# A change to a kernel

A Trainium2 kernel in raw Bass. Each change is traced through the code before it is run; then its result is given, and at the end why.

## The inputs

From the reference program:

~~~python
D_MODEL = 1024
BATCH = 1
SEQ = 512
DEPTH = 2
N_MIXERS = 2
N_MLA = (DEPTH + 1) // 2
N_HGRN = DEPTH // 2
MLA_HEADS = 8
MLA_Q_LORA = 512
MLA_KV_LORA = 256
MLA_NOPE = 128
MLA_ROPE = 64
MLA_V = 128
ROPE_BASE = 10000.0
ATTN_BLOCK = 128
HGRN_HEADS = 8
HGRN_DK = D_MODEL // HGRN_HEADS
HGRN_DV = D_MODEL // HGRN_HEADS
HGRN_CHUNK = 32
D_FF = 4 * D_MODEL
EPS = 1e-6
CHUNK = 64
Q_BLOCK = 128
A_HEADS = 8
A_LAT = 128
IDX_HEADS = 8
IDX_DIM = 64
TOPK_MAX = 256
A_Q_COLS = A_HEADS * A_LAT
A_IN_COLS = A_Q_COLS + A_LAT + IDX_HEADS * IDX_DIM + IDX_DIM + IDX_HEADS
B_HEADS = D_MODEL // 256
B_DK = D_MODEL // B_HEADS
B_DV = 2 * B_DK
B_IN_COLS = 2 * D_MODEL + 2 * (B_HEADS * B_DV)
D_FF_2 = 2816
CONV_W = 3
N_A = (DEPTH + N_MIXERS - 1) // N_MIXERS
N_B = DEPTH // N_MIXERS
_drawn_inputs = setup_inputs
def setup_inputs(seed=0):
    out = dict(first_inputs(seed))
    for name, value in second_inputs(seed + 1).items():
        if name != "x":
            out[name + "_2"] = value
    return out
def setup_inputs(seed=0):
    import zlib
    import numpy as np
    out = dict(_drawn_inputs(seed))
    spreads = {}
    factors = {'hgrn_lb_logits': 7.977,
     'norm_mix_g_2': 3.666,
     'norm_ffn_g_2': 5.184,
     'a_q_g_2': 8.0,
     'a_k_g_2': 8.0,
     'a_iq_g_2': 8.0,
     'a_ik_g_2': 8.0,
     'b_out_g_2': 8.0,
     'f_conv_b_2': 8.0}
    for name, (base, spread) in spreads.items():
        noise = np.random.default_rng([zlib.crc32(name.encode()), seed]).standard_normal(out[name].shape)
        drawn = base * np.exp(spread * noise) if base else spread * noise
        out[name] = __import__('jax').numpy.asarray(drawn.astype(out[name].dtype))
    for name, factor in factors.items():
        out[name] = (out[name] * factor).astype(out[name].dtype)
    return out
~~~

## The kernel

This version passes the check below. Parts that the changes do not touch are left out, as marked.

~~~python
from contextlib import ExitStack
import numpy as np
import concourse.bass as bass
from concourse import mybir
F32 = mybir.dt.float32
F32R = mybir.dt.float32r
I32 = mybir.dt.int32
ALU = mybir.AluOpType
ACT = mybir.ActivationFunctionType
P = 128
T = 512
TB = T // P
D = 1024
DC = D // P
# ... lines 15 to 25 left out
DSA_HEADS, DSA_LAT, IDX_HEADS, IDX_DIM = 8, 128, 8, 64
# ... lines 27 to 67 left out
    def __init__(self, sem, per=1, credit=0):
        self.sem, self.per, self.credit = sem, per, credit
    def at(self, j, i=0):
        return self.sem, i * self.per + (j + 1 + self.credit)
class Slab:
    def __init__(self, kc, units, parts):
        self.kc, self.units, self.parts = kc, units, parts
        self.loads = len(parts(0))
# ... lines 76 to 80 left out
        self.base = before.end if before else 0
# ... lines 82 to 86 left out
        self.first, at = [], 0
# ... lines 88 to 111 left out
        last = min(self.before_last, self.slabs[-1].units) if self.turns > 1 else self.before_last
# ... lines 113 to 126 left out
def program(nc, x, positions, norm_gains, mla_w_in, mla_q_norm, mla_kv_norm, mla_w_uq, mla_w_ukv, mla_w_o, hgrn_w_in,
# ... lines 128 to 130 left out
    with ExitStack() as ctx:
        def sb(name, width, dt=F32, parts=P):
# ... lines 133 to 135 left out
        def signal(name, per=1, credit=0):
            return Signal(sem(name), per, credit)
# ... lines 138 to 144 left out
        def tile(t, c, width=T):
            return t[:, bass.ds(c * width, width)]
# ... lines 147 to 150 left out
        a_hi, a_lo = sb("a_hi", DC * T, F32R), sb("a_lo", DC * T, F32R)
        g_hi, g_lo = sb("g_hi", DC * T, F32R), sb("g_lo", DC * T, F32R)
        acc = sb("acc", DC * T)
        F = sb("F", 20 * T)
# ... lines 155 to 158 left out
        ident, ones, ones_half = tab["ident"], tab["ones"], tab["ones_half"]
        inv_freq, rope_sign, eps = (tab["small"][:, k:k + 1] for k in range(3))
        zero, halves = tab["small"][:, 3:4], tab["small"][:, 4:6]
# ... lines 162 to 165 left out
        wi_tok = sb("wi_tok", TB * IDX_HEADS)
        iq_log, iq_rstd = sb("iq_log", TB * IDX_HEADS), sb("iq_rstd", TB * IDX_HEADS)
        r_log, r_square, r_col = (sb(n, TB) for n in ("r_log", "r_square", "r_col"))
# ... lines 169 to 174 left out
        tmp = [tile(F, 4), tile(F, 5)]
        psum = [ctx.enter_context(nc.psum_tensor(f"proj{b}", [P, T], F32)) for b in range(RING)]
        aux = [ctx.enter_context(nc.psum_tensor(f"aux{b}", [P, T], F32)) for b in range(4)]
        def rows(ap, width=P):
# ... lines 179 to 181 left out
        at = 0
# ... lines 183 to 223 left out
        def plain(w, k0=0, kc=DC, width=256, col=lambda i: 0):
            v = kpn(w)
            k = k0 if callable(k0) else (lambda i: k0)
            return Slab(kc, width // P, lambda i: [(0, width, v[:, bass.ds(k(i), kc), bass.ds(col(i), width)])])
        stages = []
        def stage(n, slabs):
            s = Stage(stages[-1] if stages else None, n, slabs)
            stages.append(s)
            return s
# ... lines 233 to 257 left out
        def mlp_stage(l):
            return stage(FF // D, [plain(mlp_w1[l], col=lambda i, c=c: i * D + c * 256) for c in range(4)]
                         + [plain(mlp_w2[l], k0=lambda i: i * DC, col=lambda i, c=c: c * 256) for c in range(4)])
        st_mlp = [mlp_stage(0)]
        hg_w = kpn(hgrn_w_in[0])
        st_hg = stage(HG_HEADS, [Slab(DC, 2, lambda i, a=a: [(128 * r, 128, hg_w[:, :, bass.ds(i * P + (a + r) * D, P)])
                                                            for r in range(2)]) for a in (0, 2)])
        st_hg_o = square_out(hgrn_w_o[0])
        st_mlp.append(mlp_stage(1))
        dsa_w = kpn(a_w_in_2[0])
        o1 = DSA_HEADS * DSA_LAT
# ... lines 269 to 277 stand in the diff
            up = kpn(f_w_up_2[l])
            def blocks(n, first, size):
                pairs = [Slab(DC, 2, lambda i, j=j: [(0, P, up[:, :, bass.ds(i * D + (first + j) * P, P)]),
                                                     (P, P, up[:, :, bass.ds(i * D + FF2 + (first + j) * P, P)])])
                         for j in range(size)]
                return stage(n, pairs + [plain(f_w_down_2[l], k0=lambda i: i * DC + first, kc=size,
                                               col=lambda i, c=c: c * 256) for c in range(4)])
# ... lines 285 to 288 left out
        def ret_slabs(part, h):
# ... lines 290 to 292 left out
            if part == "out":
                return [plain(b_w_out_2[0], k0=lambda i: h(i) * (RET_DV // P), kc=RET_DV // P, width=512,
                              col=lambda i, c=c: 512 * c) for c in range(2)]
# ... lines 296 to 316 left out
        sq_ready, sq_used = signal("sq_ready"), signal("sq_used")
        log_ready, rstd_ready = signal("log_ready"), signal("rstd_ready")
# ... lines 319 to 321 left out
        def log_and_exp(act):
            act.preload_act_table_set("natural_log_exp_and_others")
        class Norm:
            squares = groups_done = 0
            def __init__(self, chunks, turns=1, groups=1, matrix=ones, size=None, bank=aux[0]):
                self.chunks, self.per, self.gper = chunks, chunks * groups, groups
                self.matrix, self.bank, self.size = matrix, bank, size or chunks * P
                self.base, self.gbase = Norm.squares, Norm.groups_done
                Norm.squares += turns * self.per
                Norm.groups_done += turns * groups
            def square(self, act, src, c, g=0, i=0):
                m, n = self.base + g * self.chunks + c, len(sq)
                before = m - n + 1 if c >= n else m - c
                if before > 0:
                    act.wait_ge(sq_used.sem, i * self.per + before)
                act.activation(sq[c % n], src, ACT.Square).then_inc(sq_ready.sem, 1)
            def sum(self, pe, c, g=0, i=0):
                m = self.base + g * self.chunks + c
                if c == 0 and self.gbase + g > 0:
                    pe.wait_ge(log_ready.sem, i * self.gper + self.gbase + g)
                pe.wait_ge(sq_ready.sem, i * self.per + m + 1)
                pe.matmul(self.bank[:], self.matrix[:], sq[c % len(sq)], start=c == 0,
                          stop=c == self.chunks - 1).then_inc(sq_used.sem, 1)
            def sum_tokens(self, pe, c, column, groups):
                m, n = self.base + c, groups.shape[1]
                if c == 0:
                    pe.wait_ge(log_ready.sem, self.gbase)
                pe.wait_ge(sq_ready.sem, m + 1)
                for b in range(TB):
                    k = column(b)
                    last = pe.matmul(self.bank[:, k:k + n], sq[c % 2][:, b * P:b * P + P], groups, start=True, stop=True)
                last.then_inc(sq_used.sem, 1)
            def root(self, act, g=0, i=0, users=None, to=rstd):
                n = self.gbase + g
                if n > 0:
                    act.wait_ge(rstd_ready.sem, i * self.gper + n)
                act.wait_ge(sq_used.sem, i * self.per + self.base + (g + 1) * self.chunks)
                act.activation(log_ms, self.bank[:], ACT.Ln, bias=eps, scale=1.0 / self.size).then_inc(log_ready.sem, 1)
                act.wait_ge(log_ready.sem, i * self.gper + n + 1)
                if users is not None:
                    act.wait_ge(*users)
                act.activation(to, log_ms, ACT.Exp, scale=-0.5).then_inc(rstd_ready.sem, 1)
            def ready(self, g=0, i=0):
                return rstd_ready.sem, i * self.gper + self.gbase + g + 1
        class AddedNorm(Norm):
# ... lines 367 to 369 left out
            def square(self, act, src, c):
                n = len(self.tiles)
                if c == 0 and self.tiles is sq and self.load:
                    log_and_exp(act)
                if self.base > 0 and c == 0:
                    act.wait_ge(sq_used.sem, self.base)
                if c > n:
                    act.wait_ge(sq_used.sem, self.base + c - n)
                act.activation(self.tiles[c % n] if c else self.running, src, ACT.Square).then_inc(sq_ready.sem, 1)
                if c == self.chunks - 1 and self.tiles is not sq and self.load:
                    log_and_exp(act)
            def add(self, dve, c):
# ... lines 382 to 386 left out
            def sum(self, pe):
                if self.gbase > 0:
                    pe.wait_ge(log_ready.sem, self.gbase)
                pe.wait_ge(sq_used.sem, self.base + self.chunks - 1)
                pe.matmul(self.bank[:], ones[:], self.total, start=True, stop=True).then_inc(sq_used.sem, 1)
        class LastDirect(AddedNorm):
            def add(self, dve, c):
# ... lines 394 to 398 left out
            def sum(self, pe):
                if self.gbase > 0:
                    pe.wait_ge(log_ready.sem, self.gbase)
                pe.wait_ge(sq_used.sem, self.base + self.chunks - 2)
                pe.matmul(self.bank[:], ones[:], self.total, start=True, stop=False).then_inc(sq_used.sem, 1)
                pe.wait_ge(sq_ready.sem, self.base + self.chunks)
                pe.matmul(self.bank[:], ones[:], self.tiles[(self.chunks - 1) % len(self.tiles)], start=False,
                          stop=True).then_inc(sq_used.sem, 1)
        class PairedNorm(Norm):
# ... lines 408 to 410 left out
            def square(self, act, src, c, i):
                if c == 0:
                    act.wait_ge(sq_used.sem, i * self.per + self.base)
                if c == 3:
                    act.wait_ge(sq_used.sem, i * self.per + self.base + 1)
                act.activation(sq[c % 2] if c else self.running, src, ACT.Square).then_inc(sq_ready.sem, 1)
            def add(self, dve, c, i):
# ... lines 418 to 422 left out
            def sum(self, pe, i):
                pe.wait_ge(log_ready.sem, i * self.gper + self.gbase)
                pe.wait_ge(sq_used.sem, i * self.per + self.base + 2)
                pe.matmul(self.bank[:], ones[:], self.total, start=True, stop=False).then_inc(sq_used.sem, 1)
                pe.wait_ge(sq_ready.sem, i * self.per + self.base + 4)
                pe.matmul(self.bank[:], ones[:], sq[1], start=False, stop=True).then_inc(sq_used.sem, 1)
# ... lines 429 to 442 left out
        def open_unit(pe, st, j, i):
            pe.wait_ge(lo_split, st.done(j, i))
            if st.base + j >= RING:
                pe.wait_ge(bank_free[st.bank(j)], st.uses(j, i))
        def unit_chunk(pe, st, j, k, kc, hi, lo, k0=0):
            r = st.bank(j)
            w = slice(k * P, k * P + P)
            xh, xl = tile(hi, k0 + k), tile(lo, k0 + k)
            pe.matmul(psum[r][:], w_hi[r][:, w], xh, start=k == 0, stop=False)
            pe.matmul(psum[r][:], w_hi[r][:, w], xl, start=False, stop=False)
            last = pe.matmul(psum[r][:], w_lo[r][:, w], xh, start=False, stop=k == kc - 1)
            if k == kc - 1:
                last.then_inc(unit_done, 1)
        def unit(pe, st, j, kc, hi, lo, i=0, k0=0, ready=None):
            open_unit(pe, st, j, i)
            for k in range(kc):
                if ready:
                    pe.wait_ge(*ready(k))
                unit_chunk(pe, st, j, k, kc, hi, lo, k0)
# ... lines 462 to 487 left out
        def arrived(eng, st, j, i=0):
            eng.wait_ge(unit_done, st.done(j, i))
            return psum[st.bank(j)]
        def taken(st, j):
            return bank_free[st.bank(j)], 1
        def emptied(eng, st, j, i=0):
            eng.wait_ge(bank_free[st.bank(j)], st.uses(j, i) + 1)
# ... lines 495 to 519 left out
            def sum_in_unit(self, pe, st, j, hi, lo):
                open_unit(pe, st, j, 0)
                for k in range(DC):
                    if k == DC // 2:
                        self.norm.sum(pe)
                    unit_chunk(pe, st, j, k, DC, hi, lo)
# ... lines 526 to 536 left out
                        dve.scalar_tensor_tensor(tmp[c % 2], tile(acc, c), gain("norm", self.gain_at + c), rstd,
                                                 ALU.mult, ALU.mult).then_inc(self.scaled.sem, 1)
# ... lines 539 to 542 left out
        class Attention:
# ... lines 544 to 605 left out
            def act(self, act, i, out_hi):
                for s in range(self.n + 5):
# ... lines 608 to 612 left out
                    if s < self.n:
                        w, r = self.keys(s), slice(s % RING, s % RING + 1)
                        act.wait_ge(*self.biased.at(s, i))
                        act.activation(self.pr[s % RING][:, 0:w], self.pr[s % RING][:, 0:w], ACT.Exp,
                                       bias=(row_bias if self.row_scale else row_min)[:, r],
                                       scale=self.row_scale(s)[1] if self.row_scale else -1.0,
# ... lines 619 to 623 left out
        def causal(table, b):
            return tab[table][:, (TB - 1 - b) * P:T]
# ... lines 626 to 629 left out
        pre_mla = LateNorm("norm", 0, tile(F, 12), sq + [tmp[0]] + [tile(F, 8 + k) for k in range(4)], load=True)
# ... lines 631 to 649 left out
        class Mlp:
            def __init__(self, l):
                self.l, self.st = l, st_mlp[l]
                self.pre = LateNorm("norm", 32 * l + 16, tile(F, 8), [tile(F, 10 + k) for k in range(DC - 1)])
# ... lines 654 to 658 left out
            def pe(self, pe):
                def block(i, first):
# ... lines 661 to 666 left out
                    for m in range(DC):
                        unit(pe, self.st, DC + m, DC, g_hi, g_lo, i,
                             ready=(lambda k: self.split.low.at(k, i)) if m == 0 else None)
# ... lines 670 to 718 left out
        class OutProj:
# ... lines 720 to 728 left out
            def pe(self, pe, ready, begun=0):
                if begun:
                    pe.wait_ge(*ready(DC - 1))
# ... lines 732 to 736 left out
            def act(self, act):
                for m in range(DC):
                    bank = arrived(act, self.st, m)
                    self.post.norm.square(act, bank[:], m)
                    act.copy(tile(acc, m), bank[:]).then_inc(*taken(self.st, m))
# ... lines 742 to 749 left out
        pre_hg = LateNorm("norm", 32, tile(F, 7), [tile(F, 10 + k) for k in range(DC - 1)])
# ... lines 751 to 767 left out
        hg_u, hg_state_ready = signal("hg_u"), signal("hg_state_ready", HG_N - 1)
        hg_o, hg_y = signal("hg_o"), signal("hg_y", credit=1)
        n_hg = Norm(1, turns=HG_HEADS, bank=aux[1])
# ... lines 771 to 773 left out
        mlp.append(Mlp(1))
        pre_dsa = LateNorm("mix", 0, tile(F, 14), [tile(F, 6 + k) for k in range(DC - 1)])
        dsa_factor = tile(F, 15)
# ... lines 777 to 795 stand in the diff
        n_dq = Norm(DSA_TURN, groups=DSA_HEADS // DSA_TURN, size=DSA_LAT, bank=aux[2])
        q_ln_ready, q_rough_ready = (signal(f"q_{n}_ready", DSA_HEADS // DSA_TURN) for n in ("ln", "rough"))
        q_step = signal("q_step", 5)
        at_dsa = [Attention(DSA_TURN, 1, DSA_SCALE, [tile(F, k) for k in (10, 11, 18, 19)], sq,
                            lambda t, g=g: (q_rstds[:, g * DSA_COLS + t:g * DSA_COLS + t + 1],
                                            q_rstd_neg[:, g * DSA_COLS + t:g * DSA_COLS + t + 1]))
# ... lines 802 to 808 stand in the diff
                self.pre = LateNorm("ffn", DC * l, tile(F, 14), load=l == 1)
                self.u = [[tile(F, 6 + 2 * s + r) for r in range(2)] for s in range(2)]
                self.x = [[aux[2 * s + r][:] for r in range(2)] for s in range(2)]
                self.parts = []
                for k, (st, first, size) in enumerate(st_ffn[l]):
                    self.parts.append((st, first, size, Split(size, st.turns), shared("ffn_tap2", 2 * size, st.turns),
                                       shared("ffn_tap1", 2 * size, st.turns), shared("ffn_tap0", 2 * size, st.turns),
                                       shared("ffn_silu", size, st.turns)))
                self.last = st_ffn[l][-1]
            def h_at(self, c):
                st, _, size = self.last
# ... lines 820 to 834 left out
            def act(self, act, h_at):
                self.pre.act(act, h_at)
                l = self.l
                for st, first, size, split, tap2, tap1, tap0, silu in self.parts:
                    def block(i):
                        for j in range(size):
                            for s in range(2):
# ... lines 842 to 844 left out
                                act.activation(u, self.x[s][j % 2], ACT.Identity, bias=conv_col(l, 3, c),
                                               scale=conv_col(l, 2, c)).then_inc(tap2.sem, 1)
# ... lines 847 to 850 left out
                            act.copy(tile(g_hi, j), self.x[1][j % 2]).then_inc(split.high.sem, 1)
                    turns(act, st.turns, block)
            def dve(self, dve, then=None):
                dve.wait_ge(*self.pre.norm.ready())
# ... lines 855 to 910 left out
        def _(sp):
# ... lines 912 to 933 left out
            for b in range(TB):
                sp.wait_ge(*out_ready.at(2 * b + 1))
                sp.dma_start(out.rearrange("a t d -> (a t) d")[b * P:b * P + P, :], acc[:, b * D:b * D + D]).then_inc(stored, 16)
            sp.wait_ge(stored, 16 * TB)
# ... lines 938 to 943 stand in the diff
                        pool.wait_ge(loaded[st.slot(q)], st.loaded(q, i))
                        v = raw_view(st.slot(q), s)
                        for m in range(s.units):
                            j = st.first[q] + m
                            r = st.bank(j)
                            if st.base + j >= RING:
# ... lines 950 to 954 left out
                            nothing = zero.rearrange("p (a b) -> p a b", a=1)
# ... lines 956 to 958 left out
                                               ALU.subtract).then_inc(hi_split, 1)
                            pool.wait_ge(hi_split, st.done(j, i))
                            if n:
# ... lines 962 to 967 stand in the diff
            act.dma_start(pos_i.bitcast(I32), positions.partition_broadcast(P)).then_inc(first_in, 16)
            for k in FIRST_TABLES:
# ... lines 970 to 985 left out
            act.activation(lb[:, DC:3 * DC], lb[:, DC:3 * DC], ACT.Exp).then_inc(lb_exp.sem, 1)
# ... lines 987 to 996 left out
            def mla_heads(st, i):
                for a in range(2):
                    for j, dst in ((0, qn[2 * a]), (1, qn[2 * a + 1]), (3, kn[2 * a]), (4, vT[0]), (5, kn[2 * a + 1]), (6, vT[1])):
                        j += PAIR * a
                        bank = arrived(act, st, j)
                        act.copy(dst, bank[:]).then_inc(*taken(st, j))
                        if j in V_AFTER:
                            hh = V_AFTER[j]
                            act.wait_ge(*v_turned.at(hh, i))
                            act.copy(vtok[hh], aux[2 + hh % 2][:]).then_inc(v_ready.sem, 1)
# ... lines 1007 to 1015 left out
            def hg_gates(i):
# ... lines 1017 to 1019 left out
                act.activation(hg_logf, hg_f, ACT.Ln).then_inc(hg_logf_ready.sem, 1)
                log_and_exp(act)
                act.wait_ge(*hg_d_ready.at(0, i))
                act.activation(hg_e[0], hg_d, ACT.Exp).then_inc(hg_e_ready.sem, 1)
                act.activation(hg_e[1], hg_d, ACT.Exp, scale=-1.0).then_inc(hg_e_ready.sem, 1)
                act.activation(hg_e[2], hg_b, ACT.Exp).then_inc(hg_e_ready.sem, 1)
                act.wait_ge(*hg_d2_ready.at(0, i))
                act.activation(hg_e[3], hg_d2, ACT.Exp).then_inc(hg_e_ready.sem, 1)
            def hg_turned(i):
                act.wait_ge(*hg_v_turned.at(0, i))
                act.copy(hg_v, aux[2][:]).then_inc(hg_v_ready.sem, 1)
                act.wait_ge(*hg_k_turned.at(0, i))
                act.copy(hg_kT, aux[1][:]).then_inc(hg_kT_ready.sem, 1)
# ... lines 1033 to 1044 left out
            log_and_exp(act)
            hg_turned(HG_HEADS - 1)
            hg_normed(HG_HEADS - 1)
# ... lines 1048 to 1074 stand in the diff
                act.wait_ge(sq_used.sem, n_dq.base + (g + 1) * DSA_TURN)
                act.wait_ge(*r_factors.at(0))
                for b in range(TB):
                    last = act.activation(act_block(q_ms[:], g, b), act_block(aux[2], g, b), ACT.Identity, bias=eps,
                                          scale=r_square[:, b:b + 1])
                last.then_inc(log_ready.sem, 1)
                act.wait_ge(log_ready.sem, n_dq.gbase + g + 1)
# ... lines 1082 to 1109 stand in the diff
            ffn[0].act(act, lambda c: (bank_free[st_dsa_o.bank(c)], st_dsa_o.uses(c) + 1))
            pre_ret.act(act, ffn[0].h_at)
            def ret_head(st, i, h, last):
                for m in range(RV):
                    act.wait_ge(*ret_v_turned.at(m, h))
                    act.copy(ret_vtok.rearrange("p (b e) -> p b e", b=TB)[:, :, m * P:(m + 1) * P],
# ... lines 1116 to 1121 left out
                for m in range(RV):
                    act.wait_ge(*ret_o.at(m, h))
                    n_ret.square(act, aux[2 + m % 2][:], m, h)
                    act.copy(ret_raw[m], aux[2 + m % 2][:]).then_inc(ret_raw_ready.sem, 1)
# ... lines 1126 to 1136 left out
        def _(dve):
# ... lines 1138 to 1208 left out
            def rotate(st, j, dst, done):
                bank = arrived(dve, st, j)
                dve.tensor_tensor(tmp[0], bank[:], rope_cos, ALU.mult)
                for r in range(0, P, MLA_ROPE // 2):
                    here = slice(r, r + MLA_ROPE // 2)
                    other = r ^ (MLA_ROPE // 2)
                    last = dve.tensor_tensor(tmp[1][here, :], bank[other:other + MLA_ROPE // 2, :], rope_sin[here, :], ALU.mult)
# ... lines 1216 to 1232 left out
                at_mla.dve(dve, i, lambda t: causal("causal", t % TB), lambda hh: tile(a_lo, i * MLA_TURN + hh),
                           lambda hh: tile(a_hi, i * MLA_TURN + hh))
# ... lines 1235 to 1276 left out
            def hg_states(i):
# ... lines 1278 to 1282 left out
                for n in range(HG_N - 1):
# ... lines 1284 to 1287 left out
                    else:
                        dve.wait_ge(*hg_state_ready.at(n - 1, i))
                        last = (n + 1) * HG_CHUNK - 1
                        dve.scalar_tensor_tensor(state(n + 1), state(n), hg_dec[:, last:last + 1], u,
                                                 ALU.mult, ALU.add).then_inc(hg_state_ready.sem, 1)
            def hg_after(i):
                dve.wait_ge(*n_hg.ready(0, i))
                dve.scalar_tensor_tensor(tmp[1], aux[0][:], gain("hg_o", 0), rstd, ALU.mult, ALU.mult).then_inc(hg_y.sem, 1)
# ... lines 1296 to 1298 left out
                dve.tensor_tensor(tmp[0], tmp[1], hg_gate, ALU.mult).then_inc(s_hg.whole.sem, 1)
# ... lines 1300 to 1310 left out
            mlp[1].dve(dve, pre_dsa)
            pre_dsa.adds(dve)
            dve.wait_ge(*pre_dsa.norm.ready())
# ... lines 1314 to 1335 stand in the diff
            by_block = lambda t, g: t[:, g * DSA_COLS:(g + 1) * DSA_COLS].rearrange("p (c b) -> p c b", b=TB)
            each_head = lambda t: t.rearrange("p (c b) -> p c b", c=1).to_broadcast([P, DSA_TURN, TB])
            def q_refine(g):
# ... lines 1339 to 1344 left out
                dve.tensor_scalar(q_work[:, s], q_work[:, s], -0.5, 1.5, ALU.mult, ALU.add).then_inc(q_step.sem, 1)
# ... lines 1346 to 1350 left out
                dve.wait_ge(*q_step.at(4, g))
                dve.tensor_scalar(q_rstd_neg[:, s], q_rstds[:, s], -1.0, None, ALU.mult).then_inc(rstd_ready.sem, 1)
                dve.wait_ge(*n_dq.ready(g))
# ... lines 1354 to 1362 stand in the diff
                        q_refine(0)
                    dve.max(top8[:], score)
                    dve.drain()
                    dve.match_replace(score, top8[:], score, GONE)
                    dve.drain()
                dve.tensor_scalar(score, score, GONE / 2, NEG, ALU.is_gt, ALU.mult).then_inc(dsa_bias_ready.sem, 1)
                if b == 1:
                    dve.wait_ge(*n_key.ready())
                    dve.scalar_tensor_tensor(dsa_kT, dsa_cT, qk_gain[:], rstd, ALU.mult, ALU.mult).then_inc(key_ready.sem, 1)
# ... lines 1372 to 1377 left out
            for m in range(DC):
                bank = arrived(dve, st_dsa_o, m)
                dve.tensor_tensor(tile(hT, m), bank[:], tile(hT, m), ALU.add).then_inc(*taken(st_dsa_o, m))
# ... lines 1381 to 1384 left out
            dve.wait_ge(*pre_ret.norm.ready())
# ... lines 1386 to 1389 left out
            def ret_rotate(st, j, i, h):
                s_ret.free(dve, 0, h)
                for s, dst in ((0, ret_q), (1, ret_k)):
# ... lines 1393 to 1397 left out
                    dve.tensor_tensor(tmp[0], p1[:], ret_sin[:], ALU.mult).then_inc(ret_part.sem, 1)
                    dve.tensor_tensor(tmp[1], p0[:], ret_sin[:], ALU.mult).then_inc(*taken(st, u0))
                    dve.tensor_tensor(dst[1], p1[:], ret_cos[:], ALU.mult).then_inc(*taken(st, u1))
                    dve.wait_ge(*ret_part.at(2 * s + 1, h))
                    dve.tensor_tensor(dst[0], dst[0], tmp[0], ALU.subtract).then_inc(ret_qk_ready.sem, 1)
                    emptied(dve, st, u1, i)
                    dve.tensor_tensor(dst[1], tmp[1], dst[1], ALU.add).then_inc(ret_qk_ready.sem, 1)
# ... lines 1405 to 1467 left out
        def _(pe):
# ... lines 1469 to 1494 left out
            def mla_heads(st, i):
                for j in range(st.per):
# ... lines 1497 to 1501 left out
                    else:
                        unit(pe, st, j, MLA_KV // P, g_hi, g_lo, k0=4,
                             ready=(lambda k: s_c.low.at(4 + k)) if j == 3 else None)
# ... lines 1505 to 1513 left out
                def score(t, o, w):
# ... lines 1515 to 1594 left out
            n_hg.sum(pe, 0, 0, HG_HEADS - 2)
# ... lines 1596 to 1599 left out
            hg_output(HG_HEADS - 1)
            n_hg.sum(pe, 0, 0, HG_HEADS - 1)
            out_hg.early(pe, (3,), hg_ready)
# ... lines 1603 to 1664 stand in the diff
                if g == 0 and t == 2:
                    for q in range(DSA_HEADS - RING, DSA_HEADS):
                        emptied(pe, st_dsa, Q0 + q)
                if g == 0 and t == 3:
                    pe.wait_ge(log_ready.sem, n_dq.gbase + DSA_HEADS // DSA_TURN)
                hh, b = g * DSA_TURN + t // TB, t % TB
                return pe.matmul(o[:, 0:w], tile(acc, hh)[:, b * P:b * P + P], dsa_kT[:, 0:w], start=True, stop=True)
            for g in range(DSA_HEADS // DSA_TURN):
# ... lines 1673 to 1726 left out
            def ret_out(st, j, i, h, paired=False):
                if paired:
                    unit_pair(pe, st, j, RV, g_hi, g_lo, i, lambda k: s_ret.low.at(k, h))
                for m in range(2 if paired else 0, DC):
                    unit(pe, st, j + m, RV, g_hi, g_lo, i,
                         ready=(lambda k: s_ret.low.at(k, h)) if m == 0 else None)
# ... lines 1733 to 1770 left out
~~~

## The check

Each version is built for the chip and then run in the instruction-level simulator with its race detector on. The run must end, and the outputs must be finite and agree with the reference within bounds. A version can fail by a data race, a semaphore race, a deadlock, NaN or inf, wrong values, a read of memory that it has not written, or a refusal by the build. The simulator fills memory that was never written with NaN and refuses most reads of bytes that still belong to an earlier tile.

## Change 1, to the kernel above

~~~diff
--- before.py
+++ after.py
@@ -269,9 +269,12 @@
         o2 = o1 + DSA_LAT
         o3 = o2 + IDX_HEADS * IDX_DIM
         IDX_KW = IDX_DIM + IDX_HEADS
-        st_dsa = stage(1, [plain(a_w_in_2[0], col=lambda i, c=c: o2 + 256 * c) for c in range(2)] + [
-            Slab(DC, 2, lambda i: [(0, IDX_KW, dsa_w[:, :, o3:o3 + IDX_KW]), (IDX_KW, P - IDX_KW, dsa_w[:, :, o3:o3 + P - IDX_KW]),
-                                   (P, P, dsa_w[:, :, o1:o2])])]
+        st_dsa = stage(1, [
+            plain(a_w_in_2[0], col=lambda i: o2),
+            plain(a_w_in_2[0], width=P, col=lambda i: o2 + 2 * P),
+            Slab(DC, 1, lambda i: [(0, IDX_KW, dsa_w[:, :, o3:o3 + IDX_KW]), (IDX_KW, P - IDX_KW, dsa_w[:, :, o3:o3 + P - IDX_KW])]),
+            plain(a_w_in_2[0], width=P, col=lambda i: o2 + 3 * P),
+            plain(a_w_in_2[0], width=P, col=lambda i: o1)]
             + [plain(a_w_in_2[0], col=lambda i, c=c: 256 * c) for c in range(4)])
         st_dsa_o = square_out(a_w_out_2[0])
         def ffn_stages(l):
@@ -777,19 +780,20 @@
         idx_q, idx_k = [tile(F, 6 + c) for c in range(4)], tile(F, 10)
         idx_keys = [idx_k, tile(F, 14)]
         dsa_cT, dsa_kT, dsa_c = tile(F, 11), tile(F, 12), tile(F, 13)
-        dsa_bias = [tile(F, 14 + b) for b in range(TB)]
-        idx_rel = [tile(F, 18), tile(F, 19)]
-        wiT = tile(F, 19)
-        IK_UNIT, C_UNIT = 4, 5
-        n_iq = Norm(IDX_HEADS // 2, size=IDX_DIM, bank=aux[1])
+        dsa_bias = [None, tmp[0], tile(F, 16), tile(F, 17)]
+        idx_rel = [tile(F, 18), tile(F, 19), tile(acc, 6), tile(acc, 7)]
+        wiT = tile(F, 16)
+        IQ_UNIT, IK_UNIT, C_UNIT = (0, 1, 2, 4), 3, 5
+        r_cols, wi_cols, iq_cols = (aux[3][:, k:k + n] for k, n in ((0, TB), (32, TB * IDX_HEADS), (64, TB * IDX_HEADS)))
+        n_iq = Norm(3, size=IDX_DIM, bank=aux[3])
         n_ik = Norm(1, matrix=ones_half, size=IDX_DIM)
+        n_iq_last = Norm(1, size=IDX_DIM, bank=aux[3])
         n_key = Norm(1, bank=aux[2])
         idx_ready, key_ready = signal("idx_ready", 2), signal("key_ready")
         c_turned, c_ready = signal("c_turned"), signal("c_ready")
         wi_turned, wi_ready, wi_scaled = signal("wi_turned"), signal("wi_ready"), signal("wi_scaled")
         r_sums, r_ready, r_factors = (signal(n) for n in ("r_sums", "r_ready", "r_factors"))
-        rel_ready, rel_taken, weighted, scored = (signal(n) for n in ("rel_ready", "rel_taken", "weighted", "scored"))
-        idx_w = [tile(F, 4 * TB + k, P) for k in range(2)]
+        rel_ready, rel_taken, rel_added = (signal(n) for n in ("rel_ready", "rel_taken", "rel_added"))
         dsa_bias_ready = signal("dsa_bias_ready")
         DSA_TURN = 4
         DSA_COLS = DSA_TURN * TB
@@ -802,7 +806,7 @@
                   for g in range(DSA_HEADS // DSA_TURN)]
         REL = [(b, h) for b in range(1, TB) for h in range(IDX_HEADS)]
         Q0 = 6
-        Q_AFTER = [range(0, 1), range(1, 3), range(3, 8)]
+        REL_SPLIT = {8: 1, 9: 2, 11: 3}
         class Ffn:
             def __init__(self, l):
                 self.l = l
@@ -938,6 +942,19 @@
         @block.gpsimd
         def _(pool):
             pool.wait_ge(first_in, FIRST_IN)
+            def rel_sums(b):
+                w = (b + 1) * P
+                if b == 1:
+                    pool.wait_ge(*wi_scaled.at(0))
+                for h in range(IDX_HEADS):
+                    r = (b - 1) * IDX_HEADS + h
+                    c = b * IDX_HEADS + h
+                    pool.wait_ge(*rel_taken.at(r))
+                    if h:
+                        pool.wait_ge(*rel_added.at(r - 1))
+                    pool.scalar_tensor_tensor(dsa_bias[b][:, 0:w], idx_rel[r % 4][:, 0:w], wi_tok[:, c:c + 1],
+                                              dsa_bias[b][:, 0:w] if h else causal("admissible", b), ALU.mult,
+                                              ALU.add).then_inc(rel_added.sem, 1)
             for st in stages:
                 def split(i):
                     for q, s in enumerate(st.slabs):
@@ -962,6 +979,8 @@
                                 pool.tensor_tensor(lo[:, 0:n], src[:, 0:n], hi[:, 0:n].bitcast(F32), ALU.subtract)
                             pool.tensor_tensor(lo[:, n:], src[:, n:], hi[:, n:].bitcast(F32),
                                                ALU.subtract).then_inc(lo_split, 1)
+                            if st is st_dsa and j in REL_SPLIT:
+                                rel_sums(REL_SPLIT[j])
                 turns(pool, st.turns, split)
         @block.scalar
         def _(act):
@@ -1048,27 +1067,43 @@
             out_hg.act(act)
             mlp[1].act(act, post_hg.added.at)
             pre_dsa.act(act, mlp[1].post.added.at, dsa_factor)
-            for g in range(4):
-                emptied(act, st_dsa, g)
+            by_head = lambda t, h0, h1: t.rearrange("p (b h) -> p b h", b=TB)[:, :, h0:h1]
+            def iq_root(n, h0, h1):
+                act.wait_ge(sq_used.sem, n.base + n.chunks)
+                act.activation(by_head(iq_log[:], h0, h1), by_head(iq_cols, h0, h1), ACT.Ln, bias=eps,
+                               scale=1.0 / IDX_DIM).then_inc(log_ready.sem, 1)
+                act.wait_ge(log_ready.sem, n.gbase + 1)
+                act.activation(by_head(iq_rstd[:], h0, h1), by_head(iq_log[:], h0, h1), ACT.Exp,
+                               scale=-0.5).then_inc(rstd_ready.sem, 1)
+            def rel_relu(r):
+                w = (REL[r][0] + 1) * P
+                if r >= 4:
+                    act.wait_ge(*rel_added.at(r - 4))
+                act.wait_ge(*rel_ready.at(r))
+                act.activation(idx_rel[r % 4][:, 0:w], aux[r % 2][:, 0:w], ACT.Relu).then_inc(rel_taken.sem, 1)
+            for g in range(3):
+                emptied(act, st_dsa, IQ_UNIT[g])
                 n_iq.square(act, idx_q[g], g)
+            act.wait_ge(*r_sums.at(0))
+            act.activation(r_log[:], r_cols, ACT.Ln, bias=eps, scale=1.0 / D).then_inc(r_ready.sem, 1)
             emptied(act, st_dsa, IK_UNIT)
             n_ik.square(act, idx_k, 0)
-            act.wait_ge(*r_sums.at(0))
-            act.activation(r_log[:], aux[3][:, 0:TB], ACT.Ln, bias=eps, scale=1.0 / D).then_inc(r_ready.sem, 1)
-            act.wait_ge(sq_used.sem, n_iq.base + n_iq.chunks)
-            act.activation(iq_log[:], aux[1][:, 0:TB * IDX_HEADS], ACT.Ln, bias=eps,
-                           scale=1.0 / IDX_DIM).then_inc(log_ready.sem, 1)
-            act.wait_ge(log_ready.sem, n_iq.gbase + 1)
-            act.activation(iq_rstd[:], iq_log[:], ACT.Exp, scale=-0.5).then_inc(rstd_ready.sem, 1)
+            iq_root(n_iq, 0, 6)
             act.wait_ge(*wi_turned.at(0))
-            act.copy(wi_tok[:], aux[3][:, 0:TB * IDX_HEADS]).then_inc(wi_ready.sem, 1)
+            act.copy(wi_tok[:], wi_cols).then_inc(wi_ready.sem, 1)
             n_ik.root(act)
+            emptied(act, st_dsa, IQ_UNIT[3])
+            n_iq_last.square(act, idx_q[3], 0)
+            rel_relu(0)
+            rel_relu(1)
+            iq_root(n_iq_last, 6, 8)
+            for r in range(2, IDX_HEADS):
+                rel_relu(r)
             act.wait_ge(*r_ready.at(0))
             act.activation(r_square[:], r_log[:], ACT.Exp, scale=-1.0).then_inc(r_ready.sem, 1)
             act.activation(r_col[:], r_log[:], ACT.Exp, scale=-0.5).then_inc(r_ready.sem, 1)
             emptied(act, st_dsa, C_UNIT)
             n_key.square(act, dsa_cT, 0)
-            act.wait_ge(*wi_scaled.at(0))
             act_block = lambda t, g, b: t[:, g * DSA_COLS:(g + 1) * DSA_COLS].rearrange("p (c b) -> p c b", b=TB)[:, :, b:b + 1]
             def q_root(g):
                 s = slice(g * DSA_COLS, (g + 1) * DSA_COLS)
@@ -1082,28 +1117,30 @@
                 act.activation(q_log[:, s], q_ms[:, s], ACT.Ln).then_inc(q_ln_ready.sem, 1)
                 act.wait_ge(*q_ln_ready.at(g))
                 act.activation(q_rough[:, s], q_log[:, s], ACT.Exp, scale=-0.5).then_inc(q_rough_ready.sem, 1)
-            for r, (b, h) in enumerate(REL):
-                w = (b + 1) * P
-                if r >= 2:
-                    act.wait_ge(*weighted.at(r - 2))
-                c = b * IDX_HEADS + h
-                act.activation(idx_w[r % 2], ident[:], ACT.Identity, bias=zero, scale=wi_tok[:, c:c + 1])
-                act.wait_ge(*rel_ready.at(r))
-                act.activation(idx_rel[r % 2][:, 0:w], aux[r % 2][:, 0:w], ACT.Relu).then_inc(rel_taken.sem, 1)
-                if r == IDX_HEADS // 2:
+            def q_take(q):
+                bank = arrived(act, st_dsa, Q0 + q)
+                n_dq.square(act, bank[:], q % DSA_TURN, q // DSA_TURN)
+                if q == 6:
+                    act.wait_ge(*rel_added.at(len(REL) - 1))
+                act.copy(tile(acc, q), bank[:]).then_inc(*taken(st_dsa, Q0 + q))
+            for h in range(IDX_HEADS):
+                rel_relu(IDX_HEADS + h)
+                if h == 4:
                     act.wait_ge(*c_turned.at(0))
                     act.copy(dsa_c, aux[2][:]).then_inc(c_ready.sem, 1)
-                if r == IDX_HEADS - 1:
-                    act.preload_act_table_set("natural_log")
-                    n_key.root(act, users=idx_ready.at(1))
-                    log_and_exp(act)
-                if h == IDX_HEADS - 1:
-                    for q in Q_AFTER[b - 1]:
-                        bank = arrived(act, st_dsa, Q0 + q)
-                        n_dq.square(act, bank[:], q % DSA_TURN, q // DSA_TURN)
-                        act.copy(tile(acc, q), bank[:]).then_inc(*taken(st_dsa, Q0 + q))
-                        if q == DSA_TURN:
-                            q_root(0)
+            act.preload_act_table_set("natural_log")
+            n_key.root(act, users=idx_ready.at(1))
+            log_and_exp(act)
+            q_take(0)
+            q_take(1)
+            for h in range(IDX_HEADS):
+                rel_relu(2 * IDX_HEADS + h)
+                if h == 3:
+                    q_take(2)
+            for q in range(3, DSA_HEADS):
+                q_take(q)
+                if q == DSA_TURN:
+                    q_root(0)
             q_root(1)
             for g in range(DSA_HEADS // DSA_TURN):
                 at_dsa[g].act(act, 0, lambda hh, g=g: tile(g_hi, g * DSA_TURN + hh))
@@ -1314,22 +1351,23 @@
             def dsa_take(g, dst):
                 bank = arrived(dve, st_dsa, g)
                 dve.tensor_tensor(dst, bank[:], dsa_factor, ALU.mult).then_inc(*taken(st_dsa, g))
-            for g in range(4):
-                dsa_take(g, idx_q[g])
+            for g in range(3):
+                dsa_take(IQ_UNIT[g], idx_q[g])
             bank = arrived(dve, st_dsa, IK_UNIT)
             for r in range(2):
                 there = slice(r * IDX_DIM, (r + 1) * IDX_DIM)
                 dve.tensor_tensor(idx_k[there, :], bank[0:IDX_DIM, :], dsa_factor[there, :], ALU.mult)
             dve.scalar_tensor_tensor(wiT[0:IDX_HEADS, :], bank[IDX_DIM:IDX_KW, :], IDX_SCALE, dsa_factor[0:IDX_HEADS, :],
                                      ALU.mult, ALU.mult).then_inc(*taken(st_dsa, IK_UNIT))
-            dsa_take(C_UNIT, dsa_cT)
-            dve.wait_ge(*wi_ready.at(0))
-            dve.wait_ge(*n_iq.ready())
-            dve.tensor_tensor(wi_tok[:], wi_tok[:], iq_rstd[:], ALU.mult).then_inc(wi_scaled.sem, 1)
             dve.wait_ge(*n_ik.ready())
             for r in (1, 0):
                 dve.scalar_tensor_tensor(idx_keys[r], idx_k, iqk_halves[:, r:r + 1], rstd, ALU.mult,
                                          ALU.mult).then_inc(idx_ready.sem, 1)
+            dsa_take(IQ_UNIT[3], idx_q[3])
+            dve.wait_ge(*wi_ready.at(0))
+            dve.wait_ge(*n_iq_last.ready())
+            dve.tensor_tensor(wi_tok[:], wi_tok[:], iq_rstd[:], ALU.mult).then_inc(wi_scaled.sem, 1)
+            dsa_take(C_UNIT, dsa_cT)
             dve.wait_ge(*r_ready.at(2))
             dve.tensor_scalar(r_square[:], r_square[:], 1.0 / DSA_LAT, None, ALU.mult).then_inc(r_factors.sem, 1)
             dve.wait_ge(*r_factors.at(0))
@@ -1354,9 +1392,7 @@
             for b in range(1, TB):
                 w = (b + 1) * P
                 score = dsa_bias[b][:, 0:w]
-                dve.wait_ge(*weighted.at(b * IDX_HEADS - 1))
-                dve.tensor_tensor(score, aux[3][:, 0:w], causal("admissible", b), ALU.add).then_inc(scored.sem, 1)
-                dve.wait_ge(*scored.at(b - 1))
+                dve.wait_ge(*rel_added.at(b * IDX_HEADS - 1))
                 rounds = TOPK // 8
                 for n in range(rounds):
                     if b == TB - 1 and n == rounds - 2:
@@ -1603,62 +1639,70 @@
             out_hg.pe(pe, hg_ready, 4)
             mlp[1].pe(pe)
             units_together(pe, st_dsa, range(3), pre_dsa, 0)
-            pre_dsa.sum_in_unit(pe, st_dsa, 3, a_hi, a_lo)
+            pre_dsa.sum_in_unit(pe, st_dsa, IK_UNIT, a_hi, a_lo)
             for b in range(TB):
-                last = pe.matmul(aux[3][:, b:b + 1], pre_dsa.norm.total[:, b * P:b * P + P], ones[:, 0:1], start=True, stop=True)
+                last = pe.matmul(r_cols[:, b:b + 1], pre_dsa.norm.total[:, b * P:b * P + P], ones[:, 0:1], start=True, stop=True)
             last.then_inc(r_sums.sem, 1)
-            def iq_sums(cs):
-                for c in cs:
-                    n_iq.sum_tokens(pe, c, lambda b: b * IDX_HEADS + 2 * c, halves)
-            open_unit(pe, st_dsa, IK_UNIT, 0)
-            for k in range(DC):
-                if k == DC // 2:
-                    iq_sums((0, 1))
-                unit_chunk(pe, st_dsa, IK_UNIT, k, DC, a_hi, a_lo)
-            iq_sums((2, 3))
-            open_unit(pe, st_dsa, C_UNIT, 0)
-            for k in range(DC):
-                if k == DC // 2:
-                    pe.wait_ge(*r_ready.at(0))
-                    emptied(pe, st_dsa, IK_UNIT)
-                    for b in range(TB):
-                        last = pe.transpose(aux[3][:, b * IDX_HEADS:(b + 1) * IDX_HEADS], wiT[0:IDX_HEADS, b * P:b * P + P],
-                                            ident[0:IDX_HEADS, 0:IDX_HEADS])
-                    last.then_inc(wi_turned.sem, 1)
-                    n_ik.sum(pe, 0)
-                unit_chunk(pe, st_dsa, C_UNIT, k, DC, a_hi, a_lo)
-            pe.wait_ge(*idx_ready.at(1))
             def q_sums(c):
                 if c == DSA_TURN:
                     pe.wait_ge(log_ready.sem, n_dq.gbase + 1)
                 n_dq.sum_tokens(pe, c, lambda b: c * TB + b, ones[:, 0:1])
-            def weigh(r):
+            def rel_score(r):
                 b, h = REL[r]
                 w = (b + 1) * P
-                pe.wait_ge(*rel_taken.at(r))
-                if h == 0 and b >= 2:
-                    pe.wait_ge(*scored.at(b - 2))
-                pe.matmul(aux[3][:, 0:w], idx_w[r % 2], idx_rel[r % 2][:, 0:w], start=h == 0,
-                          stop=h == IDX_HEADS - 1).then_inc(weighted.sem, 1)
-            for r, (b, h) in enumerate(REL):
-                w = (b + 1) * P
+                if r >= 2:
+                    pe.wait_ge(*rel_taken.at(r - 2))
                 pe.matmul(aux[r % 2][:, 0:w], idx_q[h // 2][:, b * P:b * P + P], idx_keys[h % 2][:, 0:w],
                           start=True, stop=True).then_inc(rel_ready.sem, 1)
-                if h:
-                    weigh(r - 1)
-                if r == IDX_HEADS // 2:
+            open_unit(pe, st_dsa, IQ_UNIT[3], 0)
+            for k in range(DC):
+                if k == 2:
+                    for c in range(3):
+                        n_iq.sum_tokens(pe, c, lambda b, c=c: 64 + b * IDX_HEADS + 2 * c, halves)
+                if k == 5:
+                    emptied(pe, st_dsa, IK_UNIT)
+                    for b in range(TB):
+                        last = pe.transpose(wi_cols[:, b * IDX_HEADS:(b + 1) * IDX_HEADS],
+                                            wiT[0:IDX_HEADS, b * P:b * P + P], ident[0:IDX_HEADS, 0:IDX_HEADS])
+                    last.then_inc(wi_turned.sem, 1)
+                    n_ik.sum(pe, 0)
+                unit_chunk(pe, st_dsa, IQ_UNIT[3], k, DC, a_hi, a_lo)
+            open_unit(pe, st_dsa, C_UNIT, 0)
+            for k in range(DC):
+                unit_chunk(pe, st_dsa, C_UNIT, k, DC, a_hi, a_lo)
+                if k == 2:
+                    pe.wait_ge(*idx_ready.at(1))
+                if k == 3:
+                    emptied(pe, st_dsa, IQ_UNIT[3])
+                    n_iq_last.sum_tokens(pe, 0, lambda b: 64 + b * IDX_HEADS + 6, halves)
+                if k >= 2:
+                    rel_score(k - 2)
+            rel_score(6)
+            rel_score(7)
+            open_unit(pe, st_dsa, Q0, 0)
+            for k in range(DC):
+                unit_chunk(pe, st_dsa, Q0, k, DC, a_hi, a_lo)
+                rel_score(IDX_HEADS + k)
+                if k == 4:
                     emptied(pe, st_dsa, C_UNIT)
                     turn_block(pe, aux[2], dsa_cT).then_inc(c_turned.sem, 1)
-                if h == IDX_HEADS - 1:
-                    weigh(r)
-                if r == IDX_HEADS - 1:
+            open_unit(pe, st_dsa, Q0 + 1, 0)
+            for k in range(DC):
+                if k == 2:
                     pe.wait_ge(*c_ready.at(0))
                     n_key.sum(pe, 0)
-                if h == IDX_HEADS - 1:
-                    for q in Q_AFTER[b - 1]:
-                        unit(pe, st_dsa, Q0 + q, DC, a_hi, a_lo)
-                        if q:
-                            q_sums(q - 1)
+                unit_chunk(pe, st_dsa, Q0 + 1, k, DC, a_hi, a_lo)
+            q_sums(0)
+            for q in (2, 3):
+                open_unit(pe, st_dsa, Q0 + q, 0)
+                for k in range(DC):
+                    unit_chunk(pe, st_dsa, Q0 + q, k, DC, a_hi, a_lo)
+                    if k % 2:
+                        rel_score(2 * IDX_HEADS + (q - 2) * (DC // 2) + k // 2)
+                q_sums(q - 1)
+            for q in range(4, DSA_HEADS):
+                unit(pe, st_dsa, Q0 + q, DC, a_hi, a_lo)
+                q_sums(q - 1)
             q_sums(DSA_HEADS - 1)
             pe.wait_ge(*key_ready.at(0))
             def dsa_score(g, t, o, w):
~~~

### Trace

1. Hunks in diff order.
 - `st_dsa`: seven slabs become nine, with units 2,1,1,1,1,2,2,2,2. The total stays 14; IK becomes unit 3, the fourth IQ unit 4, C stays 5 and queries stay 6..13.
 - Names: `dsa_bias` moves to F4/F16/F17, `idx_rel` gains acc 6 and 7, `wiT` moves to F16. `r_cols`, `wi_cols`, `iq_cols` are columns 0..3, 32..63 and 64..95 of `aux[3]`. `n_iq` shrinks to three chunks in `aux[3]`, and `n_iq_last` is new. `rel_added` replaces `weighted` and `scored`.
 - Pool: `rel_sums(1..3)` after the splits of units 8, 9 and 11.
 - ACT: `iq_root`, `rel_relu`, `q_take`, reordered.
 - DVE: takes reordered; top-k waits on `rel_added`.
 - PE: scores interleaved with units 4..9; the `aux[3]` weighing matmuls are gone.

2. Slabs. The `width=P` slab has kc 8 and one unit. The IK slab has parts of 72 and 56 columns, 128 in all, with two loads. Units are addressed through `st.first[q] + m`: slab first units are 0,2,3,4,5,6,8,10,12, matching `IQ_UNIT=(0,1,2,4)`, `IK_UNIT=3`, `C_UNIT=5`, `Q0=6`. Slot arithmetic is in left-out lines.

3. Norm counters. Construction order is `n_iq`(3), `n_ik`, `n_iq_last`, `n_key`, then `n_dq`. ACT squares run in that order, and so do PE sums: three at `k == 2` of unit 4, `n_ik.sum` at `k == 5`, `n_iq_last` at `k == 3` of unit C, `n_key` in unit 7, then `q_sums(0)`. Logs and rstds follow the same order. Counts therefore agree with their bases.

4. Do Pool, ACT and PE lock up?
 - First trips: `rel_score(0)` and `rel_score(1)` wait for no `rel_taken`. `rel_relu(0..3)` need no `rel_added`. `rel_relu(2)` follows `iq_root(n_iq_last, ...)`, whose sum PE issues at `k == 3`, before `rel_score(2)`. `rel_score(6)` needs `rel_taken.at(4)`, which needs `rel_added.at(0)`. Pool reaches that after split 8, with units up to 4 finished, and after `wi_scaled`, which needs only `n_iq_last.ready()` and `wi_ready`.
 - Middle: `rel_relu(12)` needs `rel_added.at(8)`, from Pool after split 9. PE issues `rel_score(12)` and then `turn_block`; ACT copies `dsa_c` next, so `rel_score(15)`, waiting for taken 13, proceeds.
 - Last: `rel_relu(20)` comes after `q_take(2)`, which needs unit 8, whose last chunk precedes `rel_score(19)`. It also needs `rel_added.at(16)`, after split 11. Splits 10 and 11 need units 6 and 7, both past. `rel_score(22)` waits for taken 20. Unit 12 needs split 12, behind `rel_sums(3)`, whose relus all precede `q_take(3)`. No cycle appears in these lines.

5. Buffers.
 - acc 6 and 7 as `idx_rel[2..3]`: `q_take(6)` waits `rel_added.at(len(REL) - 1)` before overwriting acc 6, and `q_take(7)` follows it on ACT.
 - `wiT` in F16 against `dsa_bias[2]`: Pool writes F16 after `rel_taken.at(8)`. PE's score 8 was issued after the transposes, and their completion is carried by `wi_turned`, then the `wi_ready` behind `wi_scaled`. Ordered.
 - F4 as `dsa_bias[1]`: first written after `wi_scaled`, an increment by DVE following its earlier tmp work. Whether the attention's left-out lines use tmp[0] cannot be settled.
 - Pool's read-modify-write of one bias tile: `pool.wait_ge(*rel_added.at(r - 1))` closes each step. All its operands are in SBUF, so the ban on PSUM for GpSimd is respected.
 - `iq_log` is split by head: chunks 0..2 write columns `64 + 8b + 2c`, heads 0..5; the last writes 6 and 7. `iq_rstd` is complete when DVE passes `n_iq_last.ready()`.

6. `aux[3]` now hosts three column groups. Removed from PE is `pe.wait_ge(*r_ready.at(0))`, formerly ahead of the next write to this bank. Question: is ACT's read of `r_cols` ordered with the next PE write? ACT runs squares 0, 1, 2, then waits `r_sums` and reads `r_cols` into `r_log`, incrementing `r_ready`. PE, at `k == 2` of unit 4, runs `n_iq.sum_tokens(0..2)` into columns from 64. Its waits are `log_ready` at `n_iq.gbase` (pre_dsa's log), `sq_ready` up to base+3, and in `open_unit` `lo_split` and unit 0's `bank_free`. The third `sq_ready` increment belongs to the square issued before the `r_log` read, so it says nothing about that read. No PE wait in this stretch names `r_ready`.

7. So PE writes and an ACT read of one bank, on the same 128 partitions, are unordered. The Trainium skill's PSUM page says TensorE writing while ScalarE reads one bank and quadrant collides even when the columns are disjoint, and that guarding must be by bank. Disjoint columns therefore do not close it. The kernel's own `q_sums` guards exactly this case: at `c == DSA_TURN` it waits for `log_ready` though group 1's columns (16..31) differ from group 0's.

8. A second pair: at `k == 5` PE transposes into `wi_cols` after only `emptied(pe, st_dsa, IK_UNIT)`, a DVE event. ACT's `iq_root(n_iq, 0, 6)` reads `iq_cols` after `sq_used` reaches base+3. PE waits for that log only inside `n_ik.sum`, after the transposes. Unordered as well.

9. Third pair: `n_iq_last.sum_tokens` against the `wi_cols` copy. PE has passed `idx_ready.at(1)`, which DVE raises after `n_ik.ready()`, and ACT's `n_ik.root` follows the copy and the first `iq_root`. The copy's `wi_ready` is not waited by PE, but ACT's queue is strict FIFO and the root's completed increments follow it. This pair closes, so only the first two stand.

10. The values would be right in the absence of collision: each small matmul has `start=True, stop=True`, and clearing bits leaves the data of other columns. Deadlock and semaphore counts closed above. The fault met first is the missing order in `aux[3]` between the `r_log` read and `n_iq.sum_tokens`, followed by transposes against `iq_root`. The forecast is a PSUM bank race. The remaining doubt is whether the detector treats disjoint columns as one bank here.

Verdict before the run: it fails with a data race (chance of passing: 32 in 100).

### Result

The version was refused by the build.

~~~text
ValueError: I-1536: Engine Pool is invalid for TensorScalarPtr instruction. Must be DVE. A scalar_tensor_tensor runs only on the Vector engine (DVE), and the compiler refuses the program. Use nc.vector.scalar_tensor_tensor
  line 984, in _: turns(pool, st.turns, split)
  line 116, in turns: body(0)
  line 983, in split: rel_sums(REL_SPLIT[j])
  line 955, in rel_sums: pool.scalar_tensor_tensor(dsa_bias[b][:, 0:w], idx_rel[r % 4][:, 0:w], wi_tok[:, c:c + 1],
~~~

## Trying a fix

The build refuses an operation on an engine, not a race: Engine Pool is invalid for TensorScalarPtr, which `pool.scalar_tensor_tensor` becomes. The traceback runs through `turns`, `split` and `rel_sums`, at line 955. The change added that call to weigh each `idx_rel` tile by a `wi_tok` column; step 5 checked only its memory. The repair can compute `idx_rel * wi_tok + bias` with Pool's own instructions. `pool.tensor_tensor` already serves the splits, so a broadcast multiply in place and an ordered add suffice. Moving the sums into the top-k loop would lock up: Vector waits for `r_ready.at(2)` first, behind `rel_relu(7)`, which needs `rel_added.at(3)`. Separately, steps 6 and 8 name unordered `aux[3]` accesses, a fault the refusal hides; two Tensor waits close them.

~~~diff
--- before.py
+++ after.py
@@ -794,5 +794,5 @@
         wi_turned, wi_ready, wi_scaled = signal("wi_turned"), signal("wi_ready"), signal("wi_scaled")
         r_sums, r_ready, r_factors = (signal(n) for n in ("r_sums", "r_ready", "r_factors"))
-        rel_ready, rel_taken, rel_added = (signal(n) for n in ("rel_ready", "rel_taken", "rel_added"))
+        rel_ready, rel_taken, rel_weighted, rel_added = (signal(n) for n in ("rel_ready", "rel_taken", "rel_weighted", "rel_added"))
         dsa_bias_ready = signal("dsa_bias_ready")
         DSA_TURN = 4
@@ -951,9 +951,13 @@
                     c = b * IDX_HEADS + h
                     pool.wait_ge(*rel_taken.at(r))
+                    rel = idx_rel[r % 4][:, 0:w].rearrange("p (a b) -> p a b", a=1)
+                    weight = wi_tok[:, c:c + 1].rearrange("p (a b) -> p a b", a=1).to_broadcast([P, 1, w])
+                    pool.tensor_tensor(rel, rel, weight, ALU.mult).then_inc(rel_weighted.sem, 1)
+                    pool.wait_ge(*rel_weighted.at(r))
                     if h:
                         pool.wait_ge(*rel_added.at(r - 1))
-                    pool.scalar_tensor_tensor(dsa_bias[b][:, 0:w], idx_rel[r % 4][:, 0:w], wi_tok[:, c:c + 1],
-                                              dsa_bias[b][:, 0:w] if h else causal("admissible", b), ALU.mult,
-                                              ALU.add).then_inc(rel_added.sem, 1)
+                    pool.tensor_tensor(dsa_bias[b][:, 0:w], idx_rel[r % 4][:, 0:w],
+                                       dsa_bias[b][:, 0:w] if h else causal("admissible", b),
+                                       ALU.add).then_inc(rel_added.sem, 1)
             for st in stages:
                 def split(i):
@@ -1658,8 +1662,10 @@
             for k in range(DC):
                 if k == 2:
+                    pe.wait_ge(*r_ready.at(0))
                     for c in range(3):
                         n_iq.sum_tokens(pe, c, lambda b, c=c: 64 + b * IDX_HEADS + 2 * c, halves)
                 if k == 5:
                     emptied(pe, st_dsa, IK_UNIT)
+                    pe.wait_ge(log_ready.sem, n_iq.gbase + 1)
                     for b in range(TB):
                         last = pe.transpose(wi_cols[:, b * IDX_HEADS:(b + 1) * IDX_HEADS],
~~~

Both Pool instructions become two-tensor operations on SBUF. `rel_weighted` orders the add after the in-place multiply, and Scalar rewrites a tile only after `rel_added`. The new semaphore restores the four that stood here before the change, and no tile is added. The two Tensor waits name events that need nothing later from Tensor, so they close no cycle. Doubt remains over the broadcast's acceptance by the build, and over tile reuse and slots in left-out lines. Chance of passing: 70 in 100.

The patched version deadlocked.

~~~text
DeadlockException: Deadlock detected!
simulate(): machine quiescent with 14 timeline(s) still parked — deadlock:
  Core 0: ACT waits for PE, PE waits for ACT.
  The program has branches, so an instruction said to be still to come may never run.
  Core 0: ACT is stuck at I-3543 (Activation, kernel.py:340): sq_used (Sem121) is 86 and must be >= 87. PE I-12501 (Matmult, kernel.py:355) would add 1, but comes 4 instructions after I-12497, where PE is stuck; 45 more instructions would add to it.
  Core 0: PE is stuck at I-12497 (EventSemaphore, just before ker
~~~

### A second try, on top of the first

The first fault is gone: the build accepts Pool's two instructions. The new one lies in the first try's patch, whose wait on `r_ready.at(0)` closed a cycle. Scalar is stuck in an `Activation` at line 340, which counts back to `square`: `sq_used` is 86 and must be 87, and Tensor's `sum_tokens` matmul at I-12501 would add 1. The rest of the message is cut. The third `n_iq.square`, likely with two `sq` tiles as `c % 2` suggests, waits for the first `n_iq` sum. Tensor held that sum until `r_ready.at(0)`, which the `r_log` read raises only after all three squares. The repair can keep the read ahead of the sums in `aux[3]` by moving the read before the squares; dropping the wait alone would reopen step 6's pair.

~~~diff
--- before.py
+++ after.py
@@ -1086,9 +1086,9 @@
                 act.wait_ge(*rel_ready.at(r))
                 act.activation(idx_rel[r % 4][:, 0:w], aux[r % 2][:, 0:w], ACT.Relu).then_inc(rel_taken.sem, 1)
+            act.wait_ge(*r_sums.at(0))
+            act.activation(r_log[:], r_cols, ACT.Ln, bias=eps, scale=1.0 / D).then_inc(r_ready.sem, 1)
             for g in range(3):
                 emptied(act, st_dsa, IQ_UNIT[g])
                 n_iq.square(act, idx_q[g], g)
-            act.wait_ge(*r_sums.at(0))
-            act.activation(r_log[:], r_cols, ACT.Ln, bias=eps, scale=1.0 / D).then_inc(r_ready.sem, 1)
             emptied(act, st_dsa, IK_UNIT)
             n_ik.square(act, idx_k, 0)
~~~

Tensor issues `r_sums` after unit 3 and before the wait at `k == 2`, and needs no `n_iq` square for it. Scalar can therefore read `r_cols` first, raise `r_ready`, and meet the sums one by one. The other added wait, on `log_ready`, follows those sums and precedes the transposes, so it stays satisfiable. Counts are unchanged. What remains is a deadlock or tile race further on, through slots and readers in left-out lines. Chance of passing: 73 in 100.

The patched version passed the check.

The run confirms that Pool's multiply and add build and that moving the read ended the deadlock; the patched version was not run on a chip. The patch cures the refusal. It gives up the fused instruction and the overlap of `n_iq` squares with the wait for `r_sums`. The first try's "need nothing later from Tensor" was false: `r_ready` needed Tensor's first `n_iq` sum. No run tested the `log_ready` wait alone.

## Why change 1 failed

The rule is the message's own: `scalar_tensor_tensor` runs only on the Vector engine, whatever memory its operands are in. Before the change Tensor weighed the scores with `idx_w` matmuls and Vector added the mask by `tensor_tensor`, so Pool needed no such instruction.

The deadlock was the first patch's own. A wait must not stand in front of work that the awaited event itself needs.

The trace in hindsight. Step 5 tested where the operands lie and took the instruction's legality on Pool for granted. The printed code gave a hint: every other printed `scalar_tensor_tensor` stands under `dve`, while Pool's printed arithmetic is `pool.tensor_tensor`. That is no proof; the engine rule itself had to be known.

The pairs of steps 6 and 8 were not put to the test, as the build stopped first and the patched version orders both. Step 6 saw that no Tensor wait names `r_ready` before the sums, but not that a Tensor wait on `r_ready` ahead of the first sum closes a cycle: the read stood behind a square that needs the first sum, so with the wait there the read had to move as well. Step 10 named a race as the fault met first; the build refused the program before any access ran.

Step 1 has two slips that did not bear on the result. The scores are interleaved with units 5, 6, 8 and 9, not with all of 4..9. `dsa_bias[2]` and `dsa_bias[3]` stay in F16 and F17; of the tiles still used, only `dsa_bias[1]` moves, from F15 to F4.

To carry over. When a change moves work to another engine, check that the engine accepts each instruction, and not only its operands' memories: `scalar_tensor_tensor` is refused on Pool, while this kernel's `tensor_tensor` multiply, add and subtract on SBUF are accepted.
